# A change to a kernel

A Trainium2 kernel in raw Bass. Each change is traced through the code before it is run; then its result is given, and at the end why.

## The inputs

From the reference program:

~~~python
D_MODEL = 1024
BATCH = 1
SEQ = 512
DEPTH = 1
MEM_LEN = 256
ROPE_THETA = 500000.0
EPS = 1e-6
NEG = -1e30
Q_BLOCK = 128
N_BRANCH = 3
BRANCH_WIDTH = 512
A_HEADS = 8
A_HEAD_DIM = 64
A_ROT = A_HEAD_DIM // 4
IDX_HEADS = 8
IDX_DIM = 64
IDX_ROT = IDX_DIM // 4
TOPK_MAX = 256
B_HEADS = 8
B_NOPE = 64
B_ROPE = 32
B_VDIM = 64
B_QK = B_NOPE + B_ROPE
B_Q_RANK = 384
B_KV_RANK = 256
M_HEADS = 4
M_HEAD_DIM = 128
SPLITS = (
    A_HEADS * A_HEAD_DIM,
    A_HEADS * A_HEAD_DIM,
    A_HEADS * A_HEAD_DIM,
    IDX_HEADS * IDX_DIM,
    IDX_DIM,
    IDX_HEADS,
    BRANCH_WIDTH,
    B_Q_RANK,
    B_KV_RANK,
    B_ROPE,
    BRANCH_WIDTH,
    M_HEADS * M_HEAD_DIM,
    BRANCH_WIDTH,
    N_BRANCH * D_MODEL,
)
D_IN = (4 * A_HEADS * A_HEAD_DIM + IDX_DIM + IDX_HEADS + BRANCH_WIDTH
        + B_Q_RANK + B_KV_RANK + B_ROPE + BRANCH_WIDTH
        + M_HEADS * M_HEAD_DIM + BRANCH_WIDTH + N_BRANCH * D_MODEL)
POOL_WINDOWS = (2, 4, 8, 16)
N_HEADS = 16
def setup_inputs(seed=0):
    out = dict(first_inputs(seed))
    for name, value in second_inputs(seed + 1).items():
        if name != "x":
            out[name + "_2"] = value
    return out
def setup_inputs(seed=0):
    import zlib
    import numpy as np
    out = dict(_drawn_inputs(seed))
    spreads = {}
    factors = {'g_norm': 8.0,
     'g_qn_a': 8.0,
     'g_kn_a': 8.0,
     'g_cq': 8.0,
     'g_ckv': 8.0,
     'g_qn_b': 8.0,
     'g_kn_b': 8.0,
     'g_mem': 8.0,
     'g_qn_m': 8.0,
     'g_kn_m': 8.0,
     'pe_k_2': 64.0,
     'pe_v_2': 30.28,
     'norm_mix_2': 8.0,
     'w_in_2': 5.917,
     'w_pool_2': 6.052,
     'pool_scale_2': 8.0,
     'w_ck1_2': 8.0,
     'w_ck2_2': 8.0,
     'w_cv1_2': 8.0,
     'w_cv2_2': 8.0,
     'w_proj_pool_2': 6.054,
     'w_proj_nsa_2': 8.0,
     'w_out_2': 5.795,
     'norm_mlp_2': 64.0,
     'w_ff1_2': 8.0,
     'w_ff2_2': 8.0}
    for name, (base, spread) in spreads.items():
        noise = np.random.default_rng([zlib.crc32(name.encode()), seed]).standard_normal(out[name].shape)
        drawn = base * np.exp(spread * noise) if base else spread * noise
        out[name] = __import__('jax').numpy.asarray(drawn.astype(out[name].dtype))
    for name, factor in factors.items():
        out[name] = (out[name] * factor).astype(out[name].dtype)
    return out
~~~

## The kernel

This version passes the check below. Parts that the changes do not touch are left out, as marked.

~~~python
from contextlib import ExitStack
import itertools
import numpy as np
import concourse.bass as bass
from concourse import mybir
ALU = mybir.AluOpType
ACT = mybir.ActivationFunctionType
AX = mybir.AxisListType
F32 = mybir.dt.float32
F32R = mybir.dt.float32r
I32 = mybir.dt.int32
P = 128
S = 512
TT = S // P
D = 1024
KT = D // P
NEG = -1e30
TAKEN = -3e38
BIG = 3e38
EPS = 1e-6
TOPK = 128
TWO_PI = 2 * np.pi
ROUND = 1.5 * 2.0 ** 23
PI_LOW = 3.1415925
QA, KA, VA, QI, KI, WI, ZA, CQ, CKV, KR, ZB, QM, ZM, GATES = (
    0, 512, 1024, 1536, 2048, 2112, 2120, 2632, 3016, 3272, 3304, 3816, 4328, 4840)
KVB, QB, KB, YTA, YTB, YTM = 0, 1024, 1792, 2760, ZB, ZM
GATED, MERGED, XRES = 512, 1536, 3816
U2, Q2, KC2, VC2, KS2, VS2, KW2, VW2, GN2, GATES2 = (
    0, 512, 1536, 1664, 1792, 1920, 2048, 2176, 2304, 2352)
IN2_W = GATES2 // 6
W1C = 2352
POOLC, WPOOLC = 3376, 3664
GATED2 = 512
NCMP = 31
HEADS = 8
WINDOWS = (2, 4, 8, 16)
# ... lines 38 to 44 stand in the diff
CMP_MAX, CMP_SHIFT, CMP_EXP = (1, 1, 30, 42), (1, 1, 34, 43), (1, 1, 35, 43)
CMP_SUM, CMP_NORM, CMP_T = (2, 10, 38, 46), (3, 11, 39, 47), (11, 19, 43, 51)
SCORE_BANKS, TURN_BANK = ((0, 1), (2, 3)), 6
PAIR_GATE0, PAIR_UQ, PAIR_UKV, PAIR_GATE1, PAIR_MERGE, PAIR_OUT1, PAIR_IN2, PAIR_M2, PAIR_OUT2, PAIR_FF = (
    48, 52, 54, 58, 54, 90, 104, 128, 156, 170)
RING = 4
IN1_AT, MEM_AT = (0, 1, 2, 3, 4, 5, 8, 9, 10, 11), (6, 7)
CKV_END = CQ + 300
IN1_PIECES = ((slice(QI, KI),), (slice(KI, ZA), slice(CQ, CKV_END)), (slice(QA, KA),), (slice(KA, VA),), (slice(VA, QI),),
              (slice(ZA, CQ),), (slice(CKV_END, ZB),), (slice(ZB, QM),), (slice(QM, ZM),), (slice(ZM, GATES),))
IN1_FEATURES = (5, 7, 9)
IN1_TWICE = 1
STRIP_GATE0, STRIP_UQ, STRIP_UKV, STRIP_GATE1, STRIP_MERGE, STRIP_OUT1, STRIP_IN2, STRIP_M2, STRIP_OUT2, STRIP_FF = (
    12, 13, 14, 17, 16, 28, 30, 36, 44, 46)
STRIPS = ("A" * 12 + "D" + "AAAA" + "D" + "DD" + "DDDD" * 2 + "DD" + "A" * 6 + "D" * 8 + "DD"
          + "D" * 8 + "DD")
PAIRS_OF = [4] * 13 + [2, 1, 2, 1] + [4] + [2, 2] + [4, 4, 2, 2] * 2 + [10, 4] + [4] * 6 + [4, 4, 2, 2, 4, 4, 4, 4] + [10, 4] + [4] * 8 + [2, 2]
PAIR_LAST, STRIP_LAST = PAIR_FF + 32, STRIP_FF + 8
PRODUCTS = (6, 1, 7, 5, 4, 2, 3)
ITEMS = (1, 6, 7, 5, 4, 2, 3)
ITEMS_D, ITEMS_P = (6, 1, 7, 5, 4), (2, 3)
OUT_PRODUCTS = (1, 7, 4, 6, 2, 5, 3)
QUADRANT = {1: (0, 0), 2: (1, 0), 3: (1, 1), 5: (0, 0), 7: (0, 1), 4: (1, 0), 6: (1, 1)}
# ... lines 68 to 72 left out
CHUNK_BUFFER = (0, 1, 0, 1, 0, 0, 0, 0)
SUM_PAIRS = [p0 + 2 * OUT_PRODUCTS.index(m) + q for p0 in (PAIR_OUT1, PAIR_OUT2) for m in OF_SUMS for q in range(2)]
# ... lines 75 to 84 left out
def in1_width(strip):
    if strip in MEM_AT:
        return S
    return sum(c.stop - c.start for c in IN1_PIECES[IN1_AT.index(strip)])
# ... lines 89 to 130 left out
def constants():
# ... lines 132 to 139 left out
    pos = (np.arange(TT)[None, :] * P + p[:, None]).astype(np.float64)
# ... lines 141 to 152 left out
    for g, w in enumerate(WINDOWS):
# ... lines 154 to 165 left out
def two_block_kernel(
# ... lines 167 to 170 left out
    with ExitStack() as ctx:
# ... lines 172 to 212 left out
        rot_b = [place(f"rot_b{r}", [P, 4, 256], where=w) for r, w in enumerate((E, E + 7680))]
        prob_t = place("prob_t", [P, 2, S], where=E + 6144)
        sc = place("sc", [P, 4, S], where=E + 7168)
        ys = [[place(f"ys_{part}{b}", [P, 4, S], F32R, where=E + 4096 * b + 2048 * k)
               for k, part in enumerate(("hi", "lo"))] for b in range(2)]
# ... lines 218 to 229 left out
        for n, name in enumerate(("b11", "b12", "b21", "b22", "t1", "t2", "t4")):
            quarter[name] = place("quarter_" + name, [P, 2, S], where=free[n])
        item_hi, item_lo = {}, {}
        for n, (m, name) in enumerate(((1, "b11"), (2, "b21"), (3, "b22"), (4, "t4"), (5, "t1"), (6, "t2"), (7, "b12"))):
            item_lo[m] = place(f"item_lo{m}", [P, 2, S], F32R, where=free[("b11", "b12", "b21", "b22", "t1", "t2", "t4").index(name)])
# ... lines 235 to 239 left out
        a1_hi, a1_lo = (place(f"a1_{part}", [P, 4, 256], F32R, where=E + 4096 + 1024 * k) for k, part in enumerate(("hi", "lo")))
        a22_hi, a22_lo = (place(f"a22_{part}", [P, 2, 256], F32R, where=E + 6144 + 512 * k) for k, part in enumerate(("hi", "lo")))
# ... lines 242 to 256 left out
        sums_d = [[nc.dram_tensor(f"sums_{part}{n}", (D, D), F32, kind="Internal").ap() for part in ("hi", "lo")]
# ... lines 258 to 311 left out
        sums = place("sums", [P, 8])
        rsum = place("rsum", [P, 8])
        cmax = place("cmax", [P, TT, HEADS])
        csum = place("csum", [P, TT, HEADS])
        gsig = place("gsig", [P, TT, 48])
        sc_c = proj[:, :, KC2:KC2 + 256].rearrange("p t (h n) -> p t h n", h=HEADS)
        probs_c = proj[:, :, POOLC:POOLC + 256]
        beside = place("beside", [P, TT, 38 * P], F32R, where=0)
        pool_parts = (beside[:, :, 2464:2976], beside[:, :, 2976:3488])
        queries = [q_parts[:, h, :] for h in range(HEADS)]
        queries2 = [queries, [projr[:, h // 2, XRES + S * (h % 2):XRES + S * (h % 2) + S] for h in range(HEADS)]]
        keys2 = [[[k_parts[:, kind, part, :] for part in range(2)] for kind in range(2)],
                 [[projr[:, 2 * kind + part, U2:U2 + S] for part in range(2)] for kind in range(2)]]
        index_keys = [ix_k[:, part, :] for part in range(2)]
        ys_a = (beside[:, :, 32:544], beside[:, :, 544:1056])
        x1_d = nc.dram_tensor("x1_d", (S, D), F32, kind="Internal").ap()
        bank = [ctx.enter_context(nc.psum_tensor(f"bank{i}", [P, 512], F32)) for i in range(8)]
        VEC = dict(norm=0, mem=8, qb=16, kb=17, qa=18, ka=19, qm=20, km=21,
                   mix=22, mlp=30, pool=38, cq=42, ckv=45, pek=47, pev=63)
        names = (
            "x_in", "x_in1", "x_in2", "x_rest", "norm_in", "gains_in", "ident_in", "mem_in", "cst_in", "late_in", "vec_in", "pos_in", "row_in", "xres_in", "spilled", "w1_in", "wc2_in", "w1v_in",
            "pool_in", "wpool_in", "fin_in", "stored",
            "hi_made", "lo_made", "pair_used", "emptied_a", "emptied_d",
            "group_done", "group_a", "group_d",
            "squares", "sq_made", "cq_squares", "b_squares", "mean_made", "root_made", "gate_half", "x_added", "x_turned", "xt_hi", "xt_lo", "r1_spread", "first_half_hi", "gate1_tanh", "r_spread", "r_turned", "r_kept", "gate_tanh", "tile_done", "stat_of", "pow_of", "stat_ready", "pow_done", "dve_step", "sin_in", "sin_out", "half_set",
            "ready_for_t", "qk_ready", "cq_ready", "b_ready", "kc_ready", "q_ready", "ix_scores", "ix_relu", "ix_acc", "z_scaled", "z_ready", "z_tanh",
            "scores", "masked", "exps", "rsums", "normed", "probs_t", "copied_a", "copied_d", "applied", "o_emptied",
            "strip_half", "heads_turned", "heads_a", "heads_d", "cmp_scores", "cmp_evicted", "cmp_turned", "cmp_taken", "cmp_shifted", "cmp_exp", "cmp_rsum", "cmp_normed", "cmp_t", "cmp_copied_a", "cmp_copied_d",
            "y_moved", "yn_hi", "yn_lo", "ysa_hi", "ysa_lo", "ys_hi", "ys_lo", "gated", "merged_in", "mhi", "mlo",
            "tanh_in", "tanh_out", "flats", "hid_in", "h_hi", "h_lo", "h_summed", "half_sums",
            "quarter_in0", "quarter_in1", "quarter_in2", "quarter_in3", "t_made", "item_hi", "item_lo", "item_lo_p", "u_made", "r_squared", "product_done", "product_added", "sums_joined",
            "zeros_set", "keys_twice", "chunk_in0", "chunk_in1", "chunk_summed", "chunk_hi", "chunk_lo", "chunk_out0", "chunk_out1", "row_sums", "sums_hi", "sums_lo", "out_added",
            "first_hi", "first_lo", "y_gained", "x_out", "x_out_f", "x_out_a", "first_gained")
        sem = {n: ctx.enter_context(nc.semaphore(n)) for n in names}
        landed_lo = [ctx.enter_context(nc.semaphore(f"landed_lo{i}")) for i in range(RING)]
        landed = [ctx.enter_context(nc.semaphore(f"landed{i}")) for i in range(RING)]
        UNITS, PASSES = [], []
        STAGE_UNITS, STAGE_PASSES = {}, {}
        def add_pass(stage, units, **empty):
            STAGE_UNITS.setdefault(stage, [len(UNITS), 0])
            STAGE_PASSES.setdefault(stage, [len(PASSES), 0])
            for j, u in enumerate(units):
                UNITS.append(dict(dict(start=True, stop=True, gate=None, k_lo=None), **u,
                                  pas=len(PASSES), first=j == 0, last=j == len(units) - 1))
            PASSES.append(dict(last=len(UNITS) - 1, **empty))
            STAGE_UNITS[stage][1] = len(UNITS)
            STAGE_PASSES[stage][1] = len(PASSES)
        def score_banks(stage, pos):
            first = {0: (4, 5), 1: (6, 7), 2: (4, 5)}.get(pos) if stage == "b" else None
# ... lines 361 to 367 stand in the diff
        def allow_mask(i):
            o = 0 if i == 1 else 256 if i == 2 else 640
            return causal_mask(0) if i == 0 else allow[:, o:o + (i + 1) * P]
        def half_rows(h):
            return slice(64 * (h % 2), 64 * (h % 2) + 64)
        def unit(h, i, width=64, **rest):
            return dict(rows=half_rows(h) if width == 64 else slice(0, P), cols=slice(i * P, (i + 1) * P), **rest)
        for pair in range(HEADS // 2):
            add_pass("a", [unit(h, i, q=q_t[half_rows(h), pair, i * P:(i + 1) * P],
                                k=k_t[half_rows(h), pair, 0:(i + 1) * P], mask=allow_mask(i), n=(i + 1) * P,
                                v=[proj[:, t, VA + 64 * h:VA + 64 * h + 64] for t in range(i + 1)], scale=64 ** -0.5)
                           for i in LARGE_SMALL for h in (2 * pair, 2 * pair + 1)],
                     z=proj[:, pair, ZA:ZA + S], y=proj[:, pair, ZA:ZA + S])
        for pair in range(HEADS // 2):
            add_pass("b", [
                unit(h, i, q=q_t[0:96, h % 4, i * P:(i + 1) * P], k=k_t[0:96, h % 4, 0:(i + 1) * P],
                     mask=causal_mask(i), n=(i + 1) * P, scale=96 ** -0.5,
                     v=[proj[:, t, KVB + 128 * h + 64:KVB + 128 * h + 128] for t in range(i + 1)])
                for i in LARGE_SMALL for h in (2 * pair, 2 * pair + 1)],
                     z=proj[:, pair, ZB:ZB + S], y=proj[:, pair, ZB:ZB + S])
        for h in range(4):
            add_pass("b", [unit(h, i, width=P, q=q_t[:, h, i * P:(i + 1) * P], k=k_t[:, h, 0:256],
                                mask=causal[:, 0:256], n=256, scale=P ** -0.5,
                                v=[kvm[:, t, 512 + P * h:512 + P * h + P] for t in range(2)]) for i in range(TT)],
                     z=proj[:, h, ZM:ZM + S], y=proj[:, h, ZM:ZM + S])
        def nsa_unit(g, pair, i, kind, odd):
            h = 2 * pair + odd
            u = dict(q=queries2[g][h][:, i * P:(i + 1) * P], scale=64 ** -0.5, stop=kind == 2,
                     start=pair % 2 == 0 and i == LARGE_SMALL[0] and kind == 1,
                     gate=gsig[:, i, 24 * g + 3 * h + kind:24 * g + 3 * h + kind + 1])
            vc = (VS2, VW2)[kind - 1] + 64 * g
            k_hi, k_lo = (part[:, 0:(i + 1) * P] for part in keys2[g][kind - 1])
            u.update(k=k_hi, k_lo=k_lo, n=(i + 1) * P, mask=causal_mask(i),
                     v=[proj[:, t, vc:vc + 64] for t in range(i + 1)])
            return unit(h, i, **u)
        for g in range(2):
            for pair in range(HEADS // 2):
                add_pass("n", [nsa_unit(g, pair, i, kind, odd)
                               for kind in (1, 2) for i in LARGE_SMALL for odd in range(2)],
                         z=None, y=proj[:, pair, Q2 + S * g:Q2 + S * g + S])
# ... lines 408 to 418 left out
        def prob_slots(stage):
            if stage == "a":
                more = [proj[:, 3, QI:QI + P], proj[:, 3, KA:KA + P]]
                more += [proj[:, t, c:c + w] for t, (c, w) in enumerate(((2720, 384), (2744, 384), (2640, 256), (2664, 256)))]
# ... lines 423 to 425 left out
            else:
                more = [sc[:].rearrange("p a b -> p (a b)")[:, 1792:2048], prob_small[:]]
                more += [proj[:, t, c:c + w] for t, (c, w) in enumerate(((KB, 384), (KB, 384), (KB + 80, 256), (KB + 104, 256)))]
            return [prob_t[:, k, :] for k in range(2)] + more
        def copied_to(homes, u):
            n = UNITS[u]["n"]
# ... lines 432 to 435 left out
        def pairs_in(stage):
            u0, u1 = STAGE_UNITS[stage]
            return u0 // 2, u1 // 2
        ORDER = {stage: list(range(*pairs_in(stage))) for stage in STAGE_UNITS}
        p_n = pairs_in("n")[0]
        for step_, turns in TURN_BEFORE.items():
            where = ORDER["b"].index(pairs_in("b")[0] + step_)
            ORDER["b"][where:where] = turns
        def entry(stage, pos):
            order = ORDER[stage]
            return order[pos] if 0 <= pos < len(order) else None
        def is_step(e):
            return isinstance(e, int)
        def applied_at(stage, pos):
# ... lines 450 to 454 left out
            return [p for p in (entry(stage, q) for q in of) if is_step(p)]
        def place_of(p):
            return (p - p_n) % 4 if p >= p_n else None
        def heads_first(stage, pos):
            behind = [entry(stage, pos - LAG[stage] - n) for n in (2, 3)]
# ... lines 460 to 462 left out
        def turn_of(e):
            k = TURNS.index(e)
            return k, k - 4 if e[0] == "m" else int(e[1])
        def key_turns(e):
            return sum(t in KEY_TURNS for t in TURNS[:TURNS.index(e) + 1])
# ... lines 468 to 473 left out
        def wait_copied(eng, u):
            if u >= 0:
                eng.wait_ge(sem["copied_d" if copier(u) == "D" else "copied_a"], copies(copier(u), u))
# ... lines 477 to 480 left out
        def _(sp):
# ... lines 482 to 541 left out
            for s in range(2):
                for q, halves in enumerate((2, 1)):
# ... lines 544 to 566 left out
            def out_weights(n, p0, w):
                for c in (4 * n + 2, 4 * n + 3):
                    sp.wait_ge(sem[f"chunk_out{CHUNK_BUFFER[c]}"], 64 * chunk_uses(c))
                for i, m in enumerate(OUT_PRODUCTS):
# ... lines 571 to 581 left out
            for j in range(6):
                c = (j + 3) % 6 * IN2_W
                for q in range(4):
# ... lines 585 to 594 left out
                    elif j == 3 and q == 0:
                        for k, w in enumerate((w_ck2_2, w_cv2_2)):
# ... lines 597 to 611 left out
            sp.wait_ge(sem["scores"], len(UNITS))
# ... lines 613 to 615 left out
            sp.wait_ge(sem["probs_t"], len(UNITS))
# ... lines 617 to 622 left out
            def ff2_quarters(f):
                b11, b12, b21, b22 = (0, "b11", 0, 0), (1, "b12", 0, 1), (2, "b21", 1, 0), (3, "b22", 1, 1)
                for n, name, q, s in (b11, b12, b22, b21) if isinstance(f, int) else (b11, b12, b21, b22):
                    if not isinstance(f, int):
                        sp.wait_ge(sem["product_done"], f * 7 + (PRODUCTS.index(RAW_FREE[name]) - 6))
# ... lines 628 to 650 left out
        def _(pool):
# ... lines 652 to 681 left out
            def attention(stage):
                slots = sc_slots(stage)
                u0 = STAGE_UNITS[stage][0]
                for u in range(*STAGE_UNITS[stage]):
                    w = UNITS[u]
                    if stage == "n" and (u - u0) % 2 == 0 and (u - u0) // 2 in CMP_NORM:
                        n = CMP_NORM.index((u - u0) // 2)
# ... lines 689 to 693 left out
                    if stage == "b" and u - u0 in (20, 28):
                        p = PAIR_MERGE + (10 if u - u0 == 20 else 11)
                        split(p, p % RING, 2, S)
                    v = slots[u % SC][:, 0:w["n"]]
                    pool.wait_ge(sem["rsums"], u // 2 + 1)
                    gate = 1.0 if w["gate"] is None else w["gate"]
                    pool.tensor_scalar(v, v, rsum[:, u % SC:u % SC + 1], gate, ALU.mult, ALU.mult)\
                        .then_inc(sem["normed"], 1)
# ... lines 702 to 709 left out
            for k, (made, done) in enumerate((("first_hi", "first_lo"), ("hi_made", "lo_made"))):
# ... lines 711 to 750 left out
            def split_out(p0):
                for i, m in enumerate(OUT_PRODUCTS):
# ... lines 753 to 770 left out
            def items_lo(i, t):
                pool.wait_ge(sem["item_lo"], at(i, lambda j: 5 * t(j) + 5))
                for m in ITEMS_P:
                    pool.wait_ge(sem["item_hi"], at(i, lambda j: 7 * t(j) + ITEMS.index(m) + 1))
# ... lines 775 to 789 left out
        def _(pe):
# ... lines 791 to 801 left out
            def scores_taken(stage):
                wait(pe, sem["masked"], STAGE_UNITS[stage][1])
            def passes_emptied(stage):
                pe.wait_ge(sem["o_emptied"], STAGE_PASSES[stage][1])
# ... lines 806 to 828 left out
            def last_pair_in_halves(s, slot, kt0, x_parts, before):
                x_hi, x_lo = x_parts
                for n, part in enumerate(((2, 3), (0, 1))):
                    before(kt0 + n)
                    for kk in range(2):
                        wh, wl, kt = w_hi[:, slot, kk, :], w_lo[:, slot, kk, :], kt0 + kk
                        for b in part:
                            c = slice(b * P, b * P + P)
                            for j, (lhs, rhs) in enumerate(((wh[:, c], x_hi[:, kt, :]), (wh[:, c], x_lo[:, kt, :]),
# ... lines 838 to 846 left out
            def strip_products(s, p0, tiles, halves, kt0, x_parts, width, feature_major, first=True, last=True,
                               tok=TT, before=None):
                x_hi, x_lo = x_parts
                for q in range(tiles):
# ... lines 851 to 854 left out
                    for kk in range(n_half):
# ... lines 856 to 860 left out
                        for b in range(tok):
# ... lines 862 to 871 left out
                            for j, (lhs, rhs) in enumerate(terms):
# ... lines 873 to 894 left out
            def out_products(n, s, p0):
                a_hi, a_lo = xt
                for i, m in enumerate(OUT_PRODUCTS):
# ... lines 898 to 903 left out
                    if m in S_ORDER:
                        k = S_ORDER.index(m)
# ... lines 906 to 909 left out
                    for q in range(2):
                        p = p0 + 2 * i + q
                        slot = p % RING
                        for j, (rows, whole) in enumerate(((rows_hi, w_hi), (rows_lo, w_hi), (rows_hi, w_lo))):
# ... lines 914 to 917 left out
                            if j < 2 and m in S_ORDER:
                                pe.wait_ge(sem[("sums_hi", "sums_lo")[j]], 4 * n + S_ORDER.index(m) + 1)
# ... lines 920 to 928 left out
                        for k in range(4):
                            turn_x(n + 1, k)
            def raw_parts(r):
                def before(kt):
                    if r and kt in (2, 3):
                        turn_x(r, 2 * kt)
                        turn_x(r, 2 * kt + 1)
                    ready = 8 * r + (max(kt, 3) if r else kt) + 1
                    pe.wait_ge(sem["xt_hi"], ready)
                    pe.wait_ge(sem["xt_lo"], ready)
                    if r == 0 and kt in (2, 3):
                        pe.wait_ge(sem["xt_lo"], 2 * kt - 2)
                        turn_x(0, 2 * kt)
                        turn_x(0, 2 * kt + 1)
                    if r == 2 and kt == 7:
                        pe.wait_ge(sem["r_spread"], 2)
                        transposes([(r_cols[:, t, :], P, P) for t in range(TT)])(bank[4]).then_inc(sem["r_turned"], 1)
                return before
            def scores(u, b, c=0):
                w = UNITS[u]
                o = bank[b][:, c:c + w["k"].shape[-1]]
                ins = pe.matmul(o, w["q"], w["k"], start=True, stop=w["k_lo"] is None)
# ... lines 951 to 971 stand in the diff
                strip(0, lambda _: IN1_AT[j], lambda _: 4 * IN1_AT[j], 4, xt, in1_width(IN1_AT[j]), j in IN1_FEATURES,
                      before=before)
            def mem_strip(b):
                strip(0, lambda _: MEM_AT[b], lambda _: 4 * MEM_AT[b], 4, (mt_hi, mt_lo), S, False, tok=2)
            def strip_left(n):
                pe.wait_ge(sem["emptied_a"], strips_emptied("A", n))
            def strip_scaled(n):
                pe.wait_ge(sem["emptied_d"], strips_emptied("D", n))
            def memory_rows(kt):
                if kt == 4:
                    strip_left(0)
                    pe.wait_ge(sem["vec_in"], 16 * 7)
                    pe.wait_ge(sem["gains_in"], 16 * 8)
                    group("vec2", 0, transposes([(vec_b[:, :], 63, P)]))
                    pe.wait_ge(sem["mem_in"], 16)
                if kt >= 4:
                    k = kt - 4
                    group("mem", k, transposes([(proj[:, t, 2792 + P * (2 * k + j):2792 + P * (2 * k + j) + P], P, P)
                                                for j in range(2) for t in range(2)]))
            def index_columns(kt):
                if kt == 4:
                    strip_left(1)
# ... lines 994 to 1001 left out
            def index_scores(part):
                def before(kt):
                    if kt == 2:
                        strip_left(2 + part)
                    if kt >= 2:
                        for n in (12 * part + 2 * kt - 4, 12 * part + 2 * kt - 3):
# ... lines 1008 to 1010 left out
                            o, q = bank[4 * (1 - part) + n % 4][:, 0:(i + 1) * P], q_parts[:, h, i * P:(i + 1) * P]
# ... lines 1012 to 1042 left out
            def first_pair():
# ... lines 1044 to 1049 left out
                for k, made in enumerate(("first_hi", "hi_made")):
# ... lines 1051 to 1055 left out
                for k, done in enumerate(("first_lo", "lo_made")):
# ... lines 1057 to 1059 left out
            def idle_products(count, n):
                for _ in range(count):
# ... lines 1062 to 1093 left out
            def turn(u, src):
                n_all, c = UNITS[u]["n"], P if place_of(u // 2) == 2 else 0
# ... lines 1096 to 1098 left out
                ins.then_inc(sem["probs_t"], 1)
            def apply_tile(u, t, src):
                w = UNITS[u]
# ... lines 1102 to 1105 left out
                if t == nt - 1:
                    ins.then_inc(sem["applied"], 1)
# ... lines 1108 to 1113 left out
            def compressed_rows(g, banks, quads=(0, 1)):
                for quad in quads:
                    pe.wait_ge(sem["cmp_evicted"], 2 * g + quad + 1)
                    transposes([(cmp_rows[:, quad, i * P:i * P + P], P, P) for i in range(TT)])(bank[banks[quad]])\
                        .then_inc(sem["cmp_turned"], 1)
            def turn_compressed(g, quad, first_pass):
# ... lines 1120 to 1122 left out
                pe.wait_ge(sem["o_emptied"], first_pass + quad)
# ... lines 1124 to 1127 left out
            def apply_compressed(g, quad, pas):
                pe.wait_ge(sem["cmp_copied_d" if quad else "cmp_copied_a"], g + 1)
                pe.wait_ge(sem["o_emptied"], pas)
                for half_ in range(2):
                    r = half_rows(half_)
                    pe.matmul(bank[4 + (pas + half_) % 2][:], v_c[r, 2 * g + half_, :], probs_c[r, :, P * quad:P * quad + P],
                              start=half_ == 1, stop=False, skip_group_check=True)
            def turn_step(stage, pos):
                p, sc_of = entry(stage, pos), sc_slots(stage)
                if is_step(p):
# ... lines 1138 to 1140 left out
                    for u in (2 * p, 2 * p + 1):
                        pe.wait_ge(sem["normed"], u + 1)
# ... lines 1143 to 1154 left out
            def heads_kept(e):
                pe.wait_ge(sem["heads_a"], TURNS.index(e) + 1)
# ... lines 1157 to 1169 left out
            def position(stage, pos):
# ... lines 1171 to 1174 left out
                e, two_back = entry(stage, pos), entry(stage, pos - 2)
                entering = pos == lag
                if entering:
                    if not nsa:
                        wait(pe, sem["masked"], 2 * two_back + 2)
                    if stage != "b":
                        pe.wait_ge(sem["gate_half"], half_no)
                if turns_first(stage, pos) or entering:
                    turn_step(stage, pos - lag)
                if entering and stage == "b":
                    pe.wait_ge(sem["gate_half"], half_no)
                if pos == lag + 1 and stage == "b":
                    strip_scaled(entry_strip_)
                if e is not None and pos >= AHEAD:
                    if two_back in TURNS:
                        heads_kept(two_back)
                    elif two_back is not None and not nsa:
                        wait(pe, sem["masked"], 2 * two_back + 2)
                    if e in TURNS:
                        turn_heads(e, score_banks(stage, pos))
                    else:
                        if stage == "b" and e - p0 in (8, 12, 16, 20):
                            heads_kept(TURNS[(e - p0 - 8) // 2 + 1])
# ... lines 1198 to 1204 stand in the diff
                        turn_compressed(n // 2, n % 2, UNITS[2 * p0]["pas"] + 4 * (n // 2))
                if not (turns_first(stage, pos) or entering):
                    turn_step(stage, pos - lag)
                if pos == (7 if nsa else 5) and stage != "b":
                    pe.wait_ge(sem["gate_half"], half_no + 1)
                for p in applied_at(stage, pos):
                    one, two = 2 * p, 2 * p + 1
                    wait_copied(pe, one)
                    wait_copied(pe, two)
                    w = UNITS[one]
                    if w["first"] and w["pas"] >= 2:
                        pe.wait_ge(sem["o_emptied"], w["pas"] - 1)
                    if w["first"] and w["pas"] == STAGE_PASSES[stage][0] + 1 and stage != "b":
                        strip_scaled(entry_strip_)
                    p_one, p_two = prob_of[one % len(prob_of)], prob_of[two % len(prob_of)]
                    if nsa and UNITS[two]["last"] and (p - p0) // 8 % 2 == 0:
                        apply_compressed((p - p0) // PER_GROUP, (p - p0) // 16 % 2, w["pas"])
                    if w["rows"] != UNITS[two]["rows"]:
                        for t in range(len(w["v"])):
                            apply_tile(one, t, p_one)
                            apply_tile(two, t, p_two)
                    else:
                        for t in range(len(w["v"])):
                            apply_tile(one, t, p_one)
                        for t in range(len(UNITS[two]["v"])):
# ... lines 1230 to 1320 left out
            def in2(j, before):
                strip(0, lambda _: STRIP_IN2 + j, lambda _: PAIR_IN2 + 4 * j, 4, xt, IN2_W, False, before=before)
# ... lines 1323 to 1352 left out
            def pool_products(kt):
# ... lines 1354 to 1365 left out
                if kt == 5:
                    for k, c in enumerate((KS2, KW2)):
# ... lines 1368 to 1398 left out
            pe.wait_ge(sem["cmp_evicted"], 2)
# ... lines 1400 to 1402 left out
            pe.wait_ge(sem["cmp_taken"], 2)
# ... lines 1404 to 1418 left out
            def last_strip(s, p0):
# ... lines 1420 to 1423 left out
                for t in range(TT):
                    c = slice(t * P, t * P + P)
                    for kt in range(4):
                        slot = (p0 + kt // 2) % RING
                        wh, wl = w_hi[:, slot, kt % 2, :], w_lo[:, slot, kt % 2, :]
                        for j, (lhs, rhs) in enumerate(((h_hi[:, kt, c], wh), (h_hi[:, kt, c], wl), (h_lo[:, kt, c], wh))):
# ... lines 1430 to 1432 left out
            def product(m, banks, first):
                (a_hi, a_lo), b_hi, b_lo = rows_of[m], item_hi[m], item_lo[m]
                for kt in range(2):
                    for u in range(2):
                        c = slice(u * P, u * P + P)
                        for j, (lhs, rhs) in enumerate(((a_hi[:, kt, c], b_hi[:, kt, :]), (a_hi[:, kt, c], b_lo[:, kt, :]),
# ... lines 1439 to 1442 left out
            def seven_products(i, parity, t):
# ... lines 1444 to 1448 left out
                for m in PRODUCTS:
                    n = ITEMS.index(m)
                    pe.wait_ge(sem["item_hi"], at(i, lambda j: 7 * t(j) + n + 1))
                    if m in ITEMS_P:
                        pe.wait_ge(sem["item_lo_p"], at(i, lambda j: 2 * t(j) + ITEMS_P.index(m) + 1))
                    else:
                        pe.wait_ge(sem["item_lo"], at(i, lambda j: 5 * t(j) + ITEMS_D.index(m) + 1))
# ... lines 1456 to 1497 left out
        def _(act):
# ... lines 1499 to 1518 left out
            def turned_hi(r, k, v, pair=None):
                act.wait_ge(sem["x_turned"], 8 * r + k + 1)
                if r:
                    act.wait_ge(sem["pair_used"], pair + 10)
# ... lines 1523 to 1526 left out
            def empty_in1(j):
                banks = strip_wait(0, lambda _: IN1_AT[j])
# ... lines 1529 to 1532 left out
            def empty_mem(b):
                banks = strip_wait(0, lambda _: MEM_AT[b])
# ... lines 1535 to 1579 left out
            def rank_squares():
                act.wait_ge(sem["emptied_a"], strips_emptied("A", IN1_AT[6]))
                for n, (c, w) in enumerate(((CQ, 384), (CKV, 256))):
# ... lines 1583 to 1594 left out
            for q in range(4):
                for k in (2 * q, 2 * q + 1):
                    turned_hi(0, k, VEC["norm"])
                if q == 0:
                    act.wait_ge(landed[0], 16)
                    for k, made in enumerate(("first_hi", "hi_made")):
# ... lines 1601 to 1607 left out
            for n, t in enumerate((1, 3)):
# ... lines 1609 to 1637 left out
            keys_hi("ik", 0, half_rows(0), index_keys)
# ... lines 1639 to 1717 left out
            def attention(stage):
# ... lines 1719 to 1721 left out
                def exps(u):
                    act.wait_ge(sem["masked"], u + 1)
                    v = sc_of[u % SC][:, 0:UNITS[u]["n"]]
                    act.activation(v, v, ACT.Exp, scale=-1.0, bias=negmax[:, u % SC:u % SC + 1],
                                   accum_out=sums[:, u % SC:u % SC + 1]).then_inc(sem["exps"], 1)
                def copy_turned(p):
                    if is_step(p) and place_of(p) != 1:
                        u = 2 * p + 1
                        act.wait_ge(sem["probs_t"], u + 1)
                        wait(act, sem["applied"], u - len(prob_of) + 1)
                        home = copied_to(prob_of, u)
                        act.activation(home, bank[TURN_BANK + u % 2][:, 0:home.shape[-1]], ACT.Copy).then_inc(sem["copied_a"], 1)
                lag = LAG[stage]
                for pos in range(len(ORDER[stage]) + lag):
                    e, p = entry(stage, pos), entry(stage, pos - lag)
                    if nsa and pos in (len(ORDER[stage]) + 1, len(ORDER[stage]) + 3):
                        next_hi(PAIR_M2 + (14 if pos == len(ORDER[stage]) + 1 else 15), S)
                    if nsa and pos % 4 == 1:
                        copy_turned(entry(stage, pos + 1 - lag))
                    if pos % 2 == 0 and not (nsa and pos % 4 == 2):
                        copy_turned(p)
                    if stage == "b" and is_step(e) and e - p0 in (20, 21, 22, 23):
                        t = e - p0 - 20
                        if t == 0:
                            act.wait_ge(sem["o_emptied"], STAGE_PASSES["a"][1] + HEADS // 2)
                        act.activation(ys_a[0][:, t, :], proj[:, t, YTA:YTA + S], ACT.Copy).then_inc(sem["ysa_hi"], 1)
                    if is_step(e):
                        exps(2 * e)
                        if pos == 2:
                            exps(2 * e + 1)
                    if nsa and is_step(e) and e - p0 in CMP_T[0::2]:
                        g = CMP_T[0::2].index(e - p0)
                        act.wait_ge(sem["cmp_t"], 2 * g + 1)
                        o = bank[4 + (UNITS[2 * p0]["pas"] + 4 * g + 1) % 2][:].rearrange("p (t n) -> p t n", t=TT)
                        act.activation(probs_c[:, :, 0:P], o, ACT.Copy).then_inc(sem["cmp_copied_a"], 1)
                    if pos % 2 == 0 and not heads_first(stage, pos + 2):
                        copy_turned(entry(stage, pos + 1 - lag))
# ... lines 1759 to 1762 left out
                    if pos != 2:
                        exps(2 * e + 1)
# ... lines 1765 to 1769 left out
                    if pos % 2 == 0 and heads_first(stage, pos + 2):
                        copy_turned(entry(stage, pos + 1 - lag))
# ... lines 1772 to 1781 left out
            def keep_compressed(g, banks, quads=(0, 1)):
                for quad in quads:
                    act.wait_ge(sem["cmp_scores"], 2 * g + quad + 1)
                    act.mul(cmp_rows[:, quad, :], bank[banks[quad]][:], 64 ** -0.5).then_inc(sem["cmp_evicted"], 1)
# ... lines 1786 to 1809 left out
            act.wait_ge(sem["o_emptied"], STAGE_PASSES["a"][1])
# ... lines 1811 to 1865 left out
            for n, name in enumerate(("ya", "yb", "ym")):
                if n == 1:
                    act.wait_ge(sem["o_emptied"], STAGE_PASSES["b"][1])
# ... lines 1869 to 1894 left out
            def squares(n, b, scratch):
                act.wait_ge(sem["squares"], 3 + 8 * n + 4 * b)
                for k, t in enumerate(OUT_TILES if n < 2 else range(TT)):
# ... lines 1898 to 1920 left out
            def empty_in2(j):
                banks = strip_wait(0, lambda _: STRIP_IN2 + j)
# ... lines 1923 to 2010 left out
            for k in range(2):
                keys_hi_once("n0", 4 + k, half_rows(0), keys2[0][k], k)
# ... lines 2013 to 2021 left out
            for k in range(2):
                keys_hi("n2", 2 + k, half_rows(1), keys2[1][k])
# ... lines 2024 to 2028 left out
            act.wait_ge(sem["o_emptied"], len(PASSES))
# ... lines 2030 to 2060 left out
            def items_hi(i, t):
                for m in ITEMS:
# ... lines 2063 to 2066 left out
                    else:
                        act.wait_ge(sem["t_made"], at(i, lambda j: 4 * t(j) + ("t1", "b12", "t2", "t4").index(name) + 1))
# ... lines 2069 to 2104 left out
        def _(dve):
# ... lines 2106 to 2202 left out
            def gain_angles(dst, g, cos, sin):
                n = cos.shape[2]
                g1, g2 = (g[:, c:c + n].unsqueeze(1).to_broadcast([P, TT, n]) for c in (0, n))
                for k, (z, gk) in enumerate(((cos, g1), (sin, g2), (cos, g2), (sin, g1))):
                    step(dve.tensor_tensor(dst[:, k], z, gk, ALU.mult))
            for k, name in enumerate(("qa", "ka")):
# ... lines 2209 to 2229 left out
            def queries_lo(name, n, parts):
                for k in range(n):
                    b = group_wait(name, k)
                    dve.wait_ge(sem["first_half_hi"], next(first_halves))
                    for h in (2 * k, 2 * k + 1):
                        if h % 2:
                            dve.wait_ge(sem["group_a"], groups_emptied("A", GROUPS[name] + k))
                        r, other = half_rows(h), half_rows(h + 1)
                        ins = dve.tensor_tensor(parts[h][other], b[r, :], parts[h][r].bitcast(F32), ALU.subtract)
                    ins.then_inc(sem["group_d"], 1)
            def keys_lo(name, k, r, parts):
                b = group_wait(name, k)
                dve.wait_ge(sem["group_a"], groups_emptied("A", GROUPS[name] + k))
                for half_ in range(2):
                    ins = dve.tensor_tensor(parts[1][half_rows(half_)], b[r, :], parts[0][r].bitcast(F32), ALU.subtract)
# ... lines 2245 to 2248 left out
            keys_lo("ik", 0, half_rows(0), index_keys)
            index = {1: allow[:, 0:256], 2: allow[:, 256:640], 3: allow[:, 640:1152]}
            for n, (i, h) in enumerate((i, h) for i in range(1, TT) for h in range(HEADS)):
# ... lines 2252 to 2255 left out
                dve.scalar_tensor_tensor(index[i], sc[:, n % 4, 0:w], wi8[:, i, h:h + 1],
                                         causal_mask(i) if h == 0 else index[i], ALU.mult, ALU.add)\
                   .then_inc(sem["ix_acc"], 1)
            dve.wait_ge(sem["ix_acc"], 24)
            for r in range(TOPK // 8):
                for i in range(1, TT):
                    step(dve.max(m8[:], index[i]))
                    step(dve.match_replace(index[i], m8[:], index[i], TAKEN))
            for i in range(1, TT):
                step(dve.tensor_scalar(index[i], index[i], 0.5 * TAKEN, NEG, ALU.is_gt, ALU.mult))
                step(dve.tensor_tensor(index[i], index[i], causal_mask(i), ALU.add))
# ... lines 2267 to 2285 left out
            for k, c in enumerate((QA, KA)):
                v = heads(c, 8, 64)
                rotate_gained(v[:, :, :, 0:8], v[:, :, :, 8:16],
                              [gained_a[:, 4 * k + j].unsqueeze(2).to_broadcast([P, TT, 8, 8]) for j in range(4)],
                              [z.rearrange("p (t h n) -> p t h n", t=TT, h=8) for z in rot_scratch(256)])
            dve.sem_inc(sem["qk_ready"], 1)
            silu(1)
            gain_angles(gained, rows["qb"][0], cosb, sinb)
            dve.wait_ge(sem["sq_made"], 3)
            dve.wait_ge(sem["cq_squares"], 8)
            head_sums(sq_m[:], 16, 4, stat2)
            mean_of(stat2, 0, 8, P)
            mean_of(stat2, 8, 4, 384)
            mean_of(stat2, 12, 4, 256)
            mean_of(stat2, 16, 16, P).then_inc(sem["mean_made"], 1)
            over_rms(1, stat2, 32)
            for n, (c, w) in enumerate(((CQ, 384), (CKV, 256))):
                v = proj[:, :, c:c + w]
                step(dve.tensor_tensor(v, v, rstd[:, 8 + 4 * n:12 + 4 * n].unsqueeze(2).to_broadcast([P, TT, w]), ALU.mult))
            dve.sem_inc(sem["cq_ready"], 1)
            head_scale(kvm[:, :, 0:512].rearrange("p t (h d) -> p t h d", h=4), 4, P, 0)
            head_scale(heads(QM, 4, P), 4, P, 16)
            def mask_step(stage, pos):
                p, sc_of = entry(stage, pos), sc_slots(stage)
# ... lines 2310 to 2316 stand in the diff
                       .then_inc(sem["masked"], 1)
            def attention(stage):
                p0, p1 = pairs_in(stage)
                prob_of = prob_slots(stage)
                nsa, lag = stage == "n", LAG[stage]
                lag_empty = 8 if nsa else lag + 3
                def sums_inverse(p):
                    if is_step(p):
                        c = 2 * p % SC
                        dve.wait_ge(sem["exps"], 2 * p + 2)
                        wait(dve, sem["normed"], 2 * p + 2 - SC)
                        dve.reciprocal(rsum[:, c:c + 2], sums[:, c:c + 2]).then_inc(sem["rsums"], 1)
                def copy_turned(p):
                    if is_step(p) and place_of(p) != 1:
                        u = 2 * p
                        dve.wait_ge(sem["probs_t"], u + 1)
                        wait(dve, sem["applied"], u - len(prob_of) + 1)
                        home = copied_to(prob_of, u)
                        dve.tensor_copy(home, bank[TURN_BANK + u % 2][:, 0:home.shape[-1]]).then_inc(sem["copied_d"], 1)
                for pos in range(len(ORDER[stage]) + lag_empty):
                    e = entry(stage, pos)
                    if pos == AHEAD:
                        sums_inverse(entry(stage, pos - 1))
                        if stage == "b":
                            empty_entrance(stage, (0, 1))
                    if not (nsa and pos % 4 == 2):
                        copy_turned(entry(stage, pos - lag))
                    emptied_pair = entry(stage, pos - lag_empty)
                    pass_done = is_step(emptied_pair) and UNITS[2 * emptied_pair + 1]["last"]
                    if pass_done and not nsa:
                        empty(UNITS[2 * emptied_pair + 1]["pas"])
# ... lines 2348 to 2355 left out
                    if nsa and pos % 4 == 1:
                        copy_turned(entry(stage, pos + 1 - lag))
                    if pos != AHEAD:
                        sums_inverse(entry(stage, pos - 1))
                    if nsa and pos in CMP_ROWS:
                        take_compressed(1, CMP_ROWS.index(pos), (CMP_BANK, CMP_BANK))
                    last_pos = pos - ORDER[stage].index(p1 - 4) - 1
# ... lines 2363 to 2367 left out
                    if nsa and is_step(e):
# ... lines 2369 to 2376 left out
                        for g in range(2):
                            if e - p0 == CMP_T[2 * g + 1]:
                                dve.wait_ge(sem["cmp_t"], 2 * g + 2)
                                o = bank[4 + (UNITS[2 * p0]["pas"] + 4 * g) % 2][:].rearrange("p (t n) -> p t n", t=TT)
# ... lines 2381 to 2383 left out
                    if nsa and pass_done:
                        empty(UNITS[2 * emptied_pair + 1]["pas"])
# ... lines 2386 to 2402 left out
            def take_compressed(g, quad, banks):
                mask = col["cmask"].rearrange("p (t n) -> p t n", t=TT).unsqueeze(2).to_broadcast([P, TT, 4, 32])
                dve.wait_ge(sem["cmp_turned"], 2 * g + quad + 1)
                dve.tensor_tensor(sc_c[:, :, 4 * quad:4 * quad + 4],
                                  bank[banks[quad]][:].rearrange("p (t h n) -> p t h n", t=TT, h=4),
                                  mask, ALU.add).then_inc(sem["cmp_taken"], 1)
            def largest_compressed(n):
                dve.wait_ge(sem["cmp_taken"], n + 1)
# ... lines 2411 to 2423 left out
            def empty(q):
# ... lines 2425 to 2427 left out
                dve.wait_ge(sem["applied"], w["last"] + 1)
                o = bank[4 + q % 2][:]
                if w["z"] is None:
                    dve.tensor_copy(w["y"], o).then_inc(sem["o_emptied"], 1)
                else:
                    dve.tensor_tensor(w["y"], o, w["z"], ALU.mult).then_inc(sem["o_emptied"], 1)
# ... lines 2434 to 2527 left out
            def sum_rows(n, part):
# ... lines 2529 to 2533 left out
                if part == 0:
# ... lines 2535 to 2550 left out
            def add_out(n, s, m):
                i = OUT_PRODUCTS.index(m)
# ... lines 2553 to 2592 left out
            def chunk_lo(c):
                dve.wait_ge(sem["chunk_hi"], c + 1)
                whole, low, high = chunk[CHUNK_BUFFER[c]]
                dve.tensor_tensor(low, whole, high.bitcast(F32), ALU.subtract)\
# ... lines 2597 to 2600 left out
            for n, c in enumerate((YTA, YTB, YTM)):
# ... lines 2602 to 2623 left out
            for k, (name, pe_col) in enumerate((("ck", VEC["pek"]), ("cv", VEC["pev"]))):
# ... lines 2625 to 2667 left out
            for k, name in enumerate(("kcmp", "vcmp")):
# ... lines 2669 to 2700 left out
            for k in range(2):
                keys_lo("n0", 4 + k, half_rows(0), keys2[0][k])
# ... lines 2703 to 2707 left out
            for k in range(2):
                keys_lo("n2", 2 + k, half_rows(1), keys2[1][k])
# ... lines 2710 to 2748 left out
            def add_product(i, t, m, banks):
                dve.wait_ge(sem["product_done"], at(i, lambda j: 7 * t(j) + PRODUCTS.index(m) + 1))
# ... lines 2751 to 2780 left out
            def weights_lo(i, t):
                for m in ITEMS_D:
                    dve.wait_ge(sem["item_hi"], at(i, lambda j: 7 * t(j) + ITEMS.index(m) + 1))
# ... lines 2784 to 2815 left out
            for k, half_ in enumerate((slice(0, 2), slice(2, 4))):
# ... lines 2817 to 2881 left out
~~~

## The check

Each version is built for the chip and then run in the instruction-level simulator with its race detector on. The run must end, and the outputs must be finite and agree with the reference within bounds. A version can fail by a data race, a semaphore race, a deadlock, NaN or inf, wrong values, a read of memory that it has not written, or a refusal by the build. The simulator fills memory that was never written with NaN and refuses most reads of bytes that still belong to an earlier tile.

## Change 1, to the kernel above

~~~diff
--- before.py
+++ after.py
@@ -38,7 +38,7 @@
 SC, LAG, AHEAD = 8, {"a": 3, "b": 3, "n": 4}, 3
 LARGE_SMALL = (3, 0, 2, 1)
 PER_GROUP = 32
-CMP_ROWS, CMP_BANK = (27, 35), 2
+CMP_ROWS, CMP_BANK = (27, 35), 0
 TURNS = ("q4", "q5", "q6", "q7", "m0", "m1", "m2", "m3")
 TURN_BEFORE = {6: TURNS[0:2], 10: TURNS[2:4], 14: TURNS[4:6], 18: TURNS[6:8]}
 KEY_TURNS = ("q4", "q5", "q6", "q7", "m0", "m2")
@@ -361,7 +361,7 @@
             return first or SCORE_BANKS[pos % 2]
         def score_places(stage, pos):
             if stage == "n":
-                return (((0, 0), (1, 0)), ((2, 0), (2, 256)), ((3, 0), (0, 0)), ((1, 0), (1, 256)))[pos % 4]
+                return ((0, 0), (1, 0)) if pos % 2 == 0 else ((2, 0), (3, 0))
             return [(b, 0) for b in score_banks(stage, pos)]
         def causal_mask(i):
             return causal[:, (TT - 1 - i) * P:S]
@@ -951,21 +951,29 @@
                 if w["k_lo"] is not None:
                     ins = pe.matmul(o, w["q"], w["k_lo"], start=False, stop=True)
                 ins.then_inc(sem["scores"], 1)
+            def scores_of_two(u, banks):
+                pair = [UNITS[u], UNITS[u + 1]]
+                for part, low in (("k", False), ("k_lo", False), ("k", True)):
+                    for odd, w in enumerate(pair):
+                        r = half_rows(odd + low)
+                        ins = pe.matmul(banks[odd][:, 0:w["n"]], w["q"][r, :], w[part][r, :], start=part == "k" and not low, stop=low)
+                        if low:
+                            ins.then_inc(sem["scores"], 1)
             def step_scores(stage, pos):
                 p, places = entry(stage, pos), score_places(stage, pos)
                 u0 = STAGE_UNITS[stage][0]
                 if pos == 2 and stage != "n":
                     pe.wait_ge(sem["masked"], 2 * entry(stage, 0) + 2)
+                if stage == "n":
+                    if 2 * p - 4 >= u0:
+                        pe.wait_ge(sem["masked"], 2 * p - 2)
+                    if pos == 1:
+                        pe.wait_ge(sem["cmp_evicted"], 4)
+                    if pos - 1 in CMP_ROWS:
+                        pe.wait_ge(sem["cmp_taken"], 3 + CMP_ROWS.index(pos - 1))
+                    scores_of_two(2 * p, [bank[b] for b, _ in places])
+                    return
                 for n, (b, c) in enumerate(places):
-                    if stage == "n":
-                        units_back = ((3, 2), (7, 8), (7, 4), (5, 6))[pos % 4][n]
-                        if 2 * p + n - units_back >= u0:
-                            pe.wait_ge(sem["masked"], 2 * p + n - units_back + 1)
-                    if stage == "n" and pos % 4 == 1 and n == 0:
-                        if pos == 1:
-                            pe.wait_ge(sem["cmp_evicted"], 4)
-                        if pos - 2 in CMP_ROWS:
-                            pe.wait_ge(sem["cmp_taken"], 3 + CMP_ROWS.index(pos - 2))
                     scores(2 * p + n, b, c)
             xt = (xt_hi, xt_lo)
             def in1(j, before=None):
@@ -1198,7 +1206,7 @@
                         step_scores(stage, pos)
                 if nsa and is_step(e):
                     if pos in CMP_ROWS:
-                        pe.wait_ge(sem["masked"], 2 * entry(stage, pos - 2) + 2)
+                        pe.wait_ge(sem["masked"], 2 * entry(stage, pos - 1) + 2)
                         compressed_rows(1, (CMP_BANK, CMP_BANK), (CMP_ROWS.index(pos),))
                     if e - p0 in CMP_T:
                         n = CMP_T.index(e - p0)
@@ -2310,7 +2318,7 @@
                 places = score_places(stage, pos)
                 for u, (b, c) in zip((2 * p, 2 * p + 1), places):
                     w = UNITS[u]
-                    dve.wait_ge(sem["scores"], 2 * p + 2 if places[0][0] == places[1][0] else u + 1)
+                    dve.wait_ge(sem["scores"], 2 * p + 2 if stage == "n" else u + 1)
                     wait(dve, sem["probs_t"], u - SC + 1)
                     dve.tensor_tensor_reduce(sc_of[u % SC][:, 0:w["n"]], bank[b][:, c:c + w["n"]], w["mask"],
                                              -w["scale"], BIG, ALU.add, ALU.min, negmax[:, u % SC:u % SC + 1])\
~~~

### Trace

1. Hunks in order.
 - `CMP_BANK` goes from 2 to 0; `CMP_ROWS` stays (27, 35).
 - `score_places` for stage "n": banks (0, 1) at even positions, (2, 3) at odd ones, always from column 0.
 - New `scores_of_two`: six 64-row matmuls per pair into two banks, with two increments of `scores`.
 - `step_scores`: for "n", a wait for `masked` 2p-2, `cmp_evicted` 4 at position 1, `cmp_taken` at `pos - 1 in CMP_ROWS`, then `scores_of_two` and return. The per-unit waits go away.
 - `position`: the wait before `compressed_rows` covers the pair at pos-1 instead of pos-2.
 - `mask_step`: stage "n" always waits for `scores` 2p+2.

2. Shapes. `nsa_unit` is listed `for kind in (1, 2) for i in LARGE_SMALL for odd in range(2)`, so units 2p and 2p+1 share i, kind and n. The widths by pos % 4 are 512, 128, 384, 256. A width of 512 fp32 is one whole 2 KiB bank, and each unit now has its own bank from column 0, so no output crosses a bank.

3. Do the half-row operands give the same product? Queries: `queries_lo` writes `parts[h][other]` from `b[r, :] - parts[h][r]`, with r = `half_rows(h)`. The high part of head h lies in its own half and the low part in the other. Since h = 2·pair + odd, `half_rows(odd)` is the high half and `half_rows(odd + 1)` the low half. Keys: `keys_lo` writes `parts[1][half_rows(half_)]` for both halves. The old matmul contracted all 128 rows of `w["q"]` with all rows of `w["k"]`, so the high key must also stand in both halves.

4. Terms for odd = 0: rows 0-63 give q_hi·k_hi, then q_hi·k_lo; rows 64-127 give q_lo·k_hi. For odd = 1 the halves swap. Only q_lo·k_lo is lost, a product of two rounding remainders and far below the main term. Every byte read was already read by the old full-row matmuls at the same program points, so no new producer wait is needed.

5. Flags. `start=part == "k" and not low` is true for the first matmul of each bank only; `stop=low` for the third. The two open groups are in different banks, so one's `first_mm` cannot clear the other's bits. The written width is the same n for all three, so both later matmuls add. The increments come on matmuls five and six, for u and then u+1, keeping the count at one per unit.

6. Could two row tiles collide in one bank? The order is m1 rows 0-63 to bank A, m2 rows 64-127 to B, m3 rows 0-63 to A, m4 rows 64-127 to B, m5 rows 64-127 to A, m6 rows 0-63 to B. The Trainium skill's PSUM page warns that overlapping writes from different row tiles into one bank and quadrant collide. The critical neighbours are m3 and m5, on A. Between them m4 uses m5's row group and has the same width. The skill's TensorE page says matmuls start and complete in program order, so m3 completes no later than m4, and m5 has to stream through the rows m4 occupies. For bank B, m6 follows m5, which follows m4 on the same rows. The overlap is therefore narrow at most: only pipeline tail could meet it. This is not closed by a semaphore; it remains the residual risk.

7. Bank reuse. Position 0 uses 0 and 1, as before. At position 1, `2 * p - 4 >= u0` is false, and `cmp_evicted` 4 is waited before banks 2 and 3. Previously bank 2 was entered there and bank 3 at position 2, both behind that same wait. Position 2 reuses 0 and 1 after `masked` reaches u0+2, that is both units of position 0. At position 30 the wait covers pair 28, at 63 pair 61. The bank parity matches exactly two pairs back, so every score is read before it is overwritten.

8. Compressed rows at position 27. `step_scores` has written banks 2 and 3. PE then waits for `masked` to cover position 26, the last user of bank 0, and transposes into bank 0. DVE reads it in `take_compressed(1, 0, ...)` after `cmp_turned` 3 and raises `cmp_taken` to 3. Position 28 is the next user of bank 0; `pos - 1` is 27, so it waits for `cmp_taken` 3. At 35 and 36 the same holds with count 4. The old release at pos - 2 would have been too late for an even-position bank; the change moved it.

9. Does the stricter wait at 27 close a cycle? PE at 27 needs the masks of pair 26. On DVE at position 27, `sums_inverse(entry(stage, pos - 1))` precedes `take_compressed` and waits for `exps` of pair 26, which need its masks. Those masks therefore precede the take in DVE's queue. They need the scores of 26, already issued, and `probs_t` of pair 22, turned by PE's `turn_step` at position 26. Nothing there needs PE beyond 27. The cycle does not form.

10. Ordinary positions. Old waits by pos % 4 reached masks through 2p, 2p-6, 2p-2 and 2p-4; the new one is always 2p-2. It tightens odd positions only. At PE position 25 it needs pair 23's masks. Their `probs_t` condition is pair 19, turned at PE position 23. The early DVE copy at pos % 4 == 1, say position 25, takes pair 22, turned on PE at position 26; PE's scores there need only pair 24's masks. The exact place of `mask_step` in DVE's loop is left out, but a mask at its own position suffices.

11. `mask_step` reads both banks only after `scores` 2p+2, so all six matmuls have finished; the smaller increment order is immaterial. For stages "a" and "b" the branch is still u + 1, and their two banks always differed, so nothing changes.

12. Stage end. Positions 62 and 63 now leave banks 0-3 occupied, where bank 2 was last used at 61 before. `scores_taken` waits for `masked` up to `STAGE_UNITS[stage][1]`, all units. Its call site is left out. The turn banks 6 and 7 and output banks 4 and 5 are untouched.

13. Weighing: banks, counts and operands agree, and the compressed transpose is fenced on both sides. The riskiest new access is m5, writing bank A from another row group than m3; it closes only by matmul program order, with m4 between on the same rows. The forecast is a pass, with a row-tile bank conflict as the main alternative.

Verdict before the run: it passes the check (chance of passing: 76 in 100).

### Result

The version failed with a data race.

~~~text
PsumBankConflict: PSUM bank conflict (core 0): PE WRITE(bank0) and the earlier PE WRITE(bank0) both use PSUM bank 0, partitions 0-31, and nothing orders them: the earlier instruction is PE instruction #3951 and engine PE is only synchronized with PE instructions through #3928. PSUM collision: two Tensor Engine matmuls from different row tiles (stationary operands at SBUF partitions 0 and 64, tiling mode 64x128) write the same PSUM bank quadrant (partitions 0-127 and 0-127) without ordering. The PE array runs different row tiles of one tiling mode concurrently; on trn2 this is NRT error 1004 (PSUM_COLLISION) at 4 or more fp32 columns per matmul and silently wrong sums at 1-2 columns.
Prior Instruction I-6414 :  PE Matmult out=[dt.float32@bank0_set:[[512, 128], [1, 512]]] in=[dt.float32r@k_parts_64_set+512:[[2048, 64], [1, 512]], dt.float32r@q_parts_62_set+384:[[4096, 64], [1, 128]]] start_tensor_calc=False stop_tensor_calc=False tile_size=(64, 128) tile_position=(0, 0) 
Current Instruction I-6416 :  PE Matmult out=[dt.float32@bank0_set:[[512, 128], [1, 512]]] in=[dt.float32r@k_parts_64_set+131072:[[2048, 64], [1, 512]], dt.float32r@q_parts_62_set+262528:[[4096, 64], [1, 128]]] start_tensor_calc=False stop_tensor_calc=True tile_size=(64, 128) tile_position=(64, 0)  update:S[scores]++1
~~~

## Trying a fix

Step 6 names the fault: I-6414 is m3 at partition 0, I-6416 is m5 at partition 64, both writing bank 0; m4 and m6 repeat it on bank B. Matmul order does not suffice: a PE wait on both `k_lo` completions must precede the third terms.

~~~diff
--- before.py
+++ after.py
@@ -342,5 +342,5 @@
             "quarter_in0", "quarter_in1", "quarter_in2", "quarter_in3", "t_made", "item_hi", "item_lo", "item_lo_p", "u_made", "r_squared", "product_done", "product_added", "sums_joined",
             "zeros_set", "keys_twice", "chunk_in0", "chunk_in1", "chunk_summed", "chunk_hi", "chunk_lo", "chunk_out0", "chunk_out1", "row_sums", "sums_hi", "sums_lo", "out_added",
-            "first_hi", "first_lo", "y_gained", "x_out", "x_out_f", "x_out_a", "first_gained")
+            "first_hi", "first_lo", "y_gained", "x_out", "x_out_f", "x_out_a", "first_gained", "row_half")
         sem = {n: ctx.enter_context(nc.semaphore(n)) for n in names}
         landed_lo = [ctx.enter_context(nc.semaphore(f"landed_lo{i}")) for i in range(RING)]
@@ -955,7 +955,11 @@
                 pair = [UNITS[u], UNITS[u + 1]]
                 for part, low in (("k", False), ("k_lo", False), ("k", True)):
+                    if low:
+                        pe.wait_ge(sem["row_half"], u - STAGE_UNITS["n"][0] + 2)
                     for odd, w in enumerate(pair):
                         r = half_rows(odd + low)
                         ins = pe.matmul(banks[odd][:, 0:w["n"]], w["q"][r, :], w[part][r, :], start=part == "k" and not low, stop=low)
+                        if part == "k_lo":
+                            ins.then_inc(sem["row_half"], 1)
                         if low:
                             ins.then_inc(sem["scores"], 1)
~~~

Both `k_lo` matmuls raise `row_half`, and the wait counts both before m5 and m6, so each bank changes row tile only after completion. The count is u minus the stage's first unit plus 2, exact while pairs are issued in order. The wait needs only earlier PE work, so it adds no cycle. One more semaphore is taken; the printed names and rings make about 155. A fault later in stage "n", hidden so far, is the remaining risk. Chance of passing: 85 in 100.

The patched version passed the check.

The run confirms that the wait on `row_half` orders the writes that the check refused and that the values still agree; the patched version was not run on a chip. It cures the fault. It gives up the overlap of a pair's third terms with its `k_lo` terms. "Both `k_lo` completions must precede the third terms" is too strict: m5 needs only m3, and m6 only m4.

## Why change 1 failed

The rule comes from the Trainium skill's PSUM page: different row tiles may not write one bank and quadrant at the same time, and software has to synchronise them. Before the change, `scores` contracted all 128 rows in stage "n", so no half-array row tiles met there; in stage "a" each unit is a single matmul into its own bank.

The hazard is real on trn2, by page and message. How often this spacing, with one matmul between, overlaps on a chip is not run.

The trace in hindsight. Step 6 failed. It named the exact pair, m3 and m5 on bank A, and cited the warning, then argued that "m3 completes no later than m4, and m5 has to stream through the rows m4 occupies". It conceded that this "is not closed by a semaphore", yet step 13 let the access close "only by matmul program order" and forecast a pass.

Program order of starts and completions was taken as separation of the PSUM writes. The TensorE page shows row tiles running concurrently, with starts about 4 ns apart, and m4 writes the other bank, so it waits for nothing on bank A. The failing `scores_of_two` has no wait, and its `scores` increments come only on the third term, too late to order m3 before m5.

Step 10 is wrong in "It tightens odd positions only": at `pos % 4 == 2` the first unit waited only for `masked` 2p-6 before, and now waits for 2p-2. This did not cause the failure.

Steps 5, 7 and 8 hold on recount: the flags, the bank reuse two pairs back, and the fence round the compressed rows.

To carry over. When matmuls on different row tiles write the same PSUM bank and quadrant, accumulating or not, look for a wait between them that covers the completion of the earlier write; TensorE program order, even with another matmul between, does not supply it.
